# A change to a kernel

A Trainium2 kernel in raw Bass. Each change is traced through the code before it is run; then its result is given, and at the end why.

## The inputs

From the reference program:

~~~python
D_MODEL = 1024
BATCH = 1
SEQ = 256
DEPTH = 1
POOL_WIDTH = D_MODEL // 2
POOL_WINDOWS = (2, 4, 8, 16)
POOL_GROUPS = len(POOL_WINDOWS)
POOL_GC = POOL_WIDTH // POOL_GROUPS
HEAD_DIM = 64
ATTN_HEADS = (D_MODEL // 2) // HEAD_DIM
ATTN_WIDTH = ATTN_HEADS * HEAD_DIM
MOBA_BLOCK = 256
MOBA_TOPK = 3
QUERY_CHUNK = 64
ROPE_THETA = 500000.0
ROT_DIM = HEAD_DIM // 4
N_BRANCH = 2
IN_WIDTH = 2 * POOL_WIDTH + 4 * ATTN_WIDTH + N_BRANCH * D_MODEL
EPS = 1e-6
DEPTH_2 = 2
CHUNK = 64
Q_BLOCK = 128
N_HEADS_SB = 8
N_HEADS_DIFF = 4
N_HEADS_CHUNK = D_MODEL // HEAD_DIM
D_SB = N_HEADS_SB * HEAD_DIM
D_DIFF = N_HEADS_DIFF * 2 * HEAD_DIM
D_MIX = D_SB + D_DIFF
D_IN_EVEN = 3 * D_SB + 3 * D_DIFF
ROT_DIM_2 = HEAD_DIM // 4
LEFT_CHUNKS = 8
BAND = (LEFT_CHUNKS + 1) * CHUNK
REL_CLIP = 128
N_REL = 2 * REL_CLIP + 1
D_FF_DENSE = 2816
N_EXPERTS = 8
TOP_K = 2
D_FF_EXPERT = 3584
RMS_EPS = 1e-6
N_EVEN = (DEPTH_2 + 1) // 2
N_ODD = DEPTH_2 // 2
F32 = jnp.float32
DEPTH_3 = 2
def setup_inputs(seed=0):
    out = dict(first_inputs(seed))
    for name, value in second_inputs(seed + 1).items():
        if name != "x":
            out[name + "_2"] = value
    for name, value in third_inputs(seed + 2).items():
        if name != "x":
            out[name + "_3"] = value
    return out
def setup_inputs(seed=0):
    import zlib
    import numpy as np
    out = dict(_drawn_inputs(seed))
    spreads = {}
    factors = {'b_ada': 2.69,
     'ev_q_norm_2': 3.016,
     'od_attn_norm_2': 2.671,
     'od_q_norm_2': 3.609,
     'od_k_norm_2': 3.009,
     'nsa_pe_k_3': 64.0,
     'nsa_pe_v_3': 4.875,
     'norm_g_3': 3.029,
     'nsa_w_ck1_3': 4.294,
     'nsa_w_ck2_3': 4.076}
    for name, (base, spread) in spreads.items():
        noise = np.random.default_rng([zlib.crc32(name.encode()), seed]).standard_normal(out[name].shape)
        drawn = base * np.exp(spread * noise) if base else spread * noise
        out[name] = jnp.asarray(drawn.astype(out[name].dtype))
    for name, factor in factors.items():
        out[name] = (out[name] * factor).astype(out[name].dtype)
    return out
~~~

## The kernel

This version passes the check below. Parts that the changes do not touch are left out, as marked.

~~~python
from contextlib import ExitStack
import numpy as np
import concourse.bass as bass
from concourse import mybir
F32 = mybir.dt.float32
F32R = mybir.dt.float32r
BF16 = mybir.dt.bfloat16
I32 = mybir.dt.int32
ALU = mybir.AluOpType
ACT = mybir.ActivationFunctionType
AX = mybir.AxisListType
S = 256
TT = S // 128
D = 1024
KD = D // 128
# ... lines 16 to 29 left out
CPAD = 32
# ... lines 31 to 44 left out
SM = {}
# ... lines 46 to 63 left out
    end = (np.arange(128) % CPAD) * 16 + 31
# ... lines 65 to 83 left out
def build(nc, t):
    ctx = ExitStack()
    with ctx:
# ... lines 87 to 91 left out
        XTH = sb("XTH", [128, KD, S], F32R)
        XTL = sb("XTL", [128, KD, S], F32R)
        HTH = sb("HTH", [128, 4, S], F32R)
        HTL = sb("HTL", [128, 4, S], F32R)
        P = sb("P", [128, TT, 5120])
        QT = sb("QT", [128, 8, S])
        KT = sb("KT", [128, 8, S])
        O = sb("O", [128, TT, D])
# ... lines 100 to 105 left out
        half = sb("half", [128, 2])
# ... lines 107 to 122 left out
        bank = [ctx.enter_context(nc.psum_tensor(f"bank{b}", [128, 512], F32)) for b in range(8)]
        E = [scr[:, 384 * i:384 * i + 384] for i in range(3)]
        E_KEYS, E_COLS = KT[:, 4:6, :].rearrange("p a s -> p (a s)")[:, 0:384], P[:, 0, 512:896]
        PT = [scr[:, 1152:1536], scr[:, 1536:1920]]
# ... lines 127 to 141 left out
        def kcols(w, c0, n, k0=0, nk=KD):
# ... lines 143 to 186 left out
        c_out2 = rows_of(w["ev_w_out_2"], 0, KD)
        ff = [(512 * i, min(512, F_DENSE - 512 * i)) for i in range(-(-F_DENSE // 512))]
        NF = len(ff)
        c_gate, c_up, c_down = [None] * NF, [None] * NF, [None] * NF
        for f, (c0, n) in enumerate(ff):
# ... lines 192 to 239 left out
        consumed = sem("consumed")
# ... lines 241 to 244 left out
        def beyond(n, count):
            end = n + 1
# ... lines 247 to 261 left out
        dve_chain = sem("dve_chain")
        act_chain = sem("act_chain")
        turn_ready, turn_act, turn_dve = sem("turn_ready"), sem("turn_act"), sem("turn_dve")
        proj_act = sem("proj_act")
# ... lines 266 to 272 stand in the diff
                self.items, self.n, self.split = items, -(-len(items) // 2), split
                self.b, self.ba, self.bd = base["turn"], base["turn_act"], base["turn_dve"]
                self.na = self.n if split else (self.n + 1) // 2
                self.nd = self.n if split else self.n // 2
                base["turn"] += self.n
                base["turn_act"] += self.na
                base["turn_dve"] += self.nd
            def pe(self, pe, ready=lambda i: None, first=0, end=None):
                for i in range(first, self.n if end is None else end):
                    ready(i)
                    if i >= 4 and self.split:
                        pe.wait_ge(turn_dve, self.bd + i - 3)
                    elif i >= 4:
                        pe.wait_ge(turn_dve if i % 2 else turn_act, (self.bd if i % 2 else self.ba) + (i - 4) // 2 + 1)
                    for j, (src, _, _) in enumerate(self.items[2 * i:2 * i + 2]):
                        for tt in range(TT):
                            last = nc.tensor.transpose(self.at(i)[:, j * S + tt * 128:j * S + tt * 128 + 128],
                                                       src(tt), ident[:, :])
                    last.then_inc(turn_ready, 1)
            def act(self, act, first=0, end=None):
                for i in range(first, self.n if end is None else end, 1 if self.split else 2):
# ... lines 294 to 297 left out
                    last.then_inc(turn_act, 1)
            def dve(self, dve, first=0, end=None):
                for i in range(first if self.split else 1, self.n if end is None else end, 1 if self.split else 2):
                    if self.split:
                        dve.wait_ge(turn_act, self.ba + i + 1)
                    else:
                        dve.wait_ge(turn_ready, self.b + i + 1)
                    for j, (_, dest, scale) in enumerate(self.items[2 * i:2 * i + 2]):
                        src = self.at(i)[:, j * S:j * S + S]
                        if self.split:
                            last = nc.vector.scalar_tensor_tensor(out=dest[1], in0=src, scalar=1.0 if scale is None else scale,
                                                                  in1=dest[0].bitcast(F32), op0=ALU.mult, op1=ALU.subtract)
                        elif scale is None:
                            last = nc.vector.tensor_copy(dest, src)
                        else:
                            last = nc.vector.tensor_scalar(dest, src, scale, None, ALU.mult)
                    last.then_inc(turn_dve, 1)
            def at(self, i):
                return bank[self.banks[i % len(self.banks)]]
            def wait(self, eng):
                eng.wait_ge(turn_act, self.ba + self.na)
                if self.nd:
# ... lines 320 to 325 stand in the diff
                self.n = len(self.groups)
                self.b, self.ba, self.bd = base["turn"], base["turn_act"], base["turn_dve"]
                self.na, self.nd = (self.n + 1) // 2, self.n // 2
                base["turn"] += self.n
                base["turn_act"] += self.na
                base["turn_dve"] += self.nd
            def pe(self, pe, first=0, end=None):
                for i in range(first, self.n if end is None else end):
                    key, srcs, _, _ = self.groups[i]
                    if i >= 4:
                        pe.wait_ge(turn_dve if i % 2 else turn_act, (self.bd if i % 2 else self.ba) + (i - 4) // 2 + 1)
                    for j, src in enumerate(srcs):
                        for tt in range(TT):
                            at_ = j * S + (1 - tt if key else tt) * 128
                            last = nc.tensor.transpose(bank[4 + i % 4][:, at_:at_ + 128], src(tt), ident[:, :])
                    last.then_inc(turn_ready, 1)
            def act(self, act, first=0, end=None):
                for i in range(first, self.n if end is None else end, 2):
# ... lines 344 to 346 left out
                    nc.scalar.activation(dest, src, ACT.Copy, scale=how).then_inc(turn_act, 1)
            def dve(self, dve, first=0, end=None):
                for i in range(first + 1, self.n if end is None else end, 2):
                    key, _, dest, how = self.groups[i]
                    src = bank[4 + i % 4][:, :]
                    dve.wait_ge(turn_ready, self.b + i + 1)
                    nc.vector.tensor_scalar(dest, src, how, None, ALU.mult).then_inc(turn_dve, 1)
            def wait(self, eng):
                eng.wait_ge(turn_act, self.ba + self.na)
                eng.wait_ge(turn_dve, self.bd + self.nd)
            def wait_queries(self, eng):
                eng.wait_ge(turn_act, self.ba + 2)
                eng.wait_ge(turn_dve, self.bd + 2)
        def three(out, x, wt, k, start, stop, check=False):
# ... lines 361 to 363 left out
        class Project:
# ... lines 365 to 371 left out
            def pe(self, pe, operand, beside={}, late=None):
                by_parts = self.by_parts
                steps = [(c, part) for part in range(2) for c in range(by_parts)]
                steps += [(c, part) for c in range(by_parts, len(self.jobs)) for part in range(len(self.jobs[c][0]))]
                for c, part in steps:
                    chunks, width, _, _ = self.jobs[c]
                    if part == 0 and c in beside:
                        beside[c]()
                    if part == 0 and c >= max(2, by_parts):
                        pe.wait_ge(proj_act, self.ba + c - 1)
                    n, k0, nk = chunks[part]
                    if (c, part) in beside:
                        beside[c, part]()
                    wt = take(pe, n)
                    if c == self.narrow:
                        self.columns(pe, wt)
                        continue
                    order = [(tt, k) for tt in range(TT) for k in range(nk)]
                    if c == 0:
                        order = [(tt, k) for k in range(nk) for tt in range(TT)]
                    for tt, k in order:
                        if (c, part, tt) in beside and k == 0:
                            beside[c, part, tt]()
                        if late and c == 0 and tt == 0 and k0 + k == 2:
                            late()
                        if c == 0 and tt == 0:
                            operand.wait_tiles(pe, k0 + k + 1)
                        last = three(self.out(c, tt)[:, 0:width], self.lhs(k0 + k, tt), wt, k,
                                     k0 + k == 0, k0 + k == KD - 1, check=True)
                    last.then_inc(consumed, 1)
            def columns(self, pe, wt):
# ... lines 403 to 407 left out
                last.then_inc(consumed, 1)
# ... lines 409 to 418 left out
            def narrow_act(self, act, n):
# ... lines 420 to 424 left out
                last.then_inc(proj_act, 1)
            def act(self, act, beside={}, during={}):
                for c, (chunks, width, dest, func) in enumerate(self.jobs):
# ... lines 428 to 431 left out
                    if c == self.narrow:
                        nc.scalar.activation(self.tall, bank[2 * c % 4][0:width, 0:S], ACT.Copy).then_inc(tall_set, 1)
                    else:
# ... lines 435 to 438 left out
                        last.then_inc(proj_act, 1)
                    if c in beside:
                        beside[c]()
            def dve(self, dve, beside={}, during={}):
                for c, (chunks, _, _, _) in enumerate(self.jobs):
                    split_until(dve, beyond(chunks[-1][0], SPLIT - 1))
                    if c in during:
                        during[c]()
                    if c in beside:
                        dve.wait_ge(proj_act, self.ba + c + 1)
                        beside[c]()
            def wait(self, eng):
                eng.wait_ge(proj_act, self.ba + len(self.jobs))
        class OutProduct:
            def __init__(self, chunks, lhs, outs=None, part_ps=None):
# ... lines 454 to 460 stand in the diff
                        late()
                    if operand:
                        operand.wait_tiles(pe, k0 + nk - (0 if operand.n > 2 else self.chunks[0][1]))
                    wt = take(pe, n)
                    closing = closes and n == self.chunks[-1][0]
                    order = [(k, half, tt) for k in range(nk) for tt in range(TT) for half in range(2)]
                    if closing:
# ... lines 468 to 473 stand in the diff
                        if late and late_k and n == self.chunks[1][0] and (k, half, tt) == (late_k, 0, 0):
                            late()
                        if closing and k == 0 and PARTS.index((half, tt)) in between:
                            between[PARTS.index((half, tt))]()
                        cut = [x[:, :, half * 512:half * 512 + 512] for x in wt]
                        last = three(self.outs(half, tt)[:, :], self.lhs(k0 + k, tt), cut, k,
                                     first and k0 + k == 0, last_ and k0 + k == total - 1, check=True)
                        if closing and k == nk - 1 and (half, tt) != PARTS[-1]:
                            last.then_inc(self.part_ps, 1)
                    last.then_inc(consumed, 1)
            def early_splits(self, eng):
                split_until(eng, beyond(self.chunks[-1][0], SPLIT - 2))
            def splits(self, eng):
                split_until(eng, beyond(self.chunks[-1][0], SPLIT - 1))
            def wait(self, eng):
                used(eng, self.chunks[-1][0])
        class Attention:
            def __init__(self, units, dv, bias, finish, pe_mask=None, bias_ready=None, fourth=E_COLS, spare_ready=None):
                self.spare_ready = spare_ready
                self.units, self.dv, self.bias, self.finish = units, dv, bias, finish
# ... lines 494 to 501 stand in the diff
            def scores(self, pe, p):
                pair_ = (2 * p, 2 * p + 1)
# ... lines 504 to 507 left out
                if self.pe_mask:
                    for i in pair_:
                        nc.tensor.matmul(self.score_bank(i)[:, 0:384], identb[:, :], self.pe_mask[:, :], start=True, stop=False,
                                         skip_group_check=True)
                for t0, (a, n) in enumerate(((0, 128), (128, 256))):
                    for i in pair_:
                        q, k, _ = self.units[i]
                        last = nc.tensor.matmul(self.score_bank(i)[:, a:a + n], q[:, a:a + 128], k[:, 128 - 128 * t0:256],
                                                start=not self.pe_mask, stop=True, skip_group_check=True)
# ... lines 517 to 532 stand in the diff
                nc.tensor.matmul(bank[g % 2 * 2][:, o], p[:, 0:128], v(0), start=True, stop=True,
                                 skip_group_check=True)
                nc.tensor.matmul(bank[g % 2 * 2 + 1][:, o], p[:, 128:256], v(1), start=True, stop=False,
# ... lines 536 to 542 stand in the diff
                        self.scores(pe, p)
                    for a in range(2):
                        if 1 <= p <= N:
# ... lines 546 to 555 stand in the diff
                    act.wait_ge(maxed, self.u + i + 1)
                    if uu == 0 and g >= 2:
                        act.wait_ge(grouped, self.g + g - 1)
                    for t0, (a, n) in enumerate(((0, 128), (128, 256))):
                        e = self.E[i % 4][:, a:a + n]
# ... lines 561 to 566 stand in the diff
                dve.wait_ge(scored, self.u + i + 1)
                if i >= 4:
                    dve.wait_ge(turned, self.u + i - 3)
# ... lines 570 to 575 left out
            def copy(self, dve, j):
                dve.wait_ge(turned, self.u + j + 1)
                if j >= 2:
                    dve.wait_ge(valued, self.u + j - 1)
                nc.vector.tensor_copy(PT[j % 2], bank[6 + j % 2][:, 0:384]).then_inc(copied, 1)
            def dve(self, dve, early=None, gate=None):
                N, G = len(self.units) // 2, self.G
# ... lines 583 to 588 stand in the diff
                for p in range(N + 3):
                    for a in range(2):
                        if p < N:
                            self.highest(dve, 2 * p + a)
# ... lines 593 to 599 stand in the diff
                    if p in due:
                        g, tiles_ = due[p]
                        if 0 in tiles_:
                            dve.wait_ge(valued, self.u + (g + 1) * G)
                            link(dve, nc.vector.reciprocal(rr[:, :, 0:G], rs[:, g % 2, :, 0:G]))
                        self.finish(dve, g, tiles_)
            def wait(self, eng):
                eng.wait_ge(grouped, self.g + len(self.units) // self.G)
# ... lines 608 to 619 left out
        def head(h, first=0, key=None):
# ... lines 621 to 628 left out
        xt = lambda kt, tt: (XTH[:, kt, tt * 128:tt * 128 + 128], XTL[:, kt, tt * 128:tt * 128 + 128])
# ... lines 630 to 632 left out
        x_ready, squared, x_half, y_half, x_done, o_copied, out_ps = (
            sem("norm_" + x) for x in ("x", "squared", "half", "y_half", "done", "copied", "out_ps"))
# ... lines 635 to 646 left out
        C = vec[:, VEC_ROWS["c"][0]:VEC_ROWS["c"][0] + 8]
# ... lines 648 to 662 left out
        TA1 = Transposes([(lambda tt, k=k: O[:, tt, k * 128:k * 128 + 128], xt_dest(4 + k), None) for k in range(4)],
                         split=True)
        gated1 = sem("gated1")
        AUP1 = OutProduct(c_aup, lambda kt, tt: xt(4 + kt, tt), lambda half, tt: bank[4 + 2 * half + tt], up_ps)
        merged = sem("merged")
        TM1 = Transposes([(lambda tt, k=k: P[:, tt, 3072 + k * 128:3200 + k * 128], xt_dest(k), None) for k in range(8)],
                         split=True)
        OUT1 = OutProduct(c_out1, xt)
        gfin_in, gfin2_in = sem("gfin_in"), sem("gfin2_in")
        GAIN = KT[:, 4:8, :].rearrange("p k s -> p (k s)")
# ... lines 673 to 683 stand in the diff
                    last = nc.vector.tensor_tensor(O[:, tt, g * 512:g * 512 + 512].rearrange("p (u d) -> p u d", d=DH),
                                                   get().bank_of(g, tt), per_head(tt, 8, DH), ALU.mult)
                if 1 in tiles_:
                    last.then_inc(grouped, 1)
# ... lines 688 to 692 left out
        def masked(i, t0):
# ... lines 694 to 712 left out
        def diff_finish(dve, g, tiles_):
# ... lines 714 to 721 left out
            last.then_inc(grouped, 1)
            dve.wait_ge(grouped, A2.g + g + 1)
# ... lines 724 to 730 left out
                    last = nc.vector.tensor_copy(O[:, tt, 0:512], bank[tt][:, :])
                last.then_inc(st_done, 1)
        A2 = Attention([(*head(u, first=4), values(2560 + 128 * (u // 2), 128)) for u in range(8)], 128,
# ... lines 734 to 740 stand in the diff
        ht = lambda kt, tt: (HTH[:, kt, tt * 128:tt * 128 + 128], HTL[:, kt, tt * 128:tt * 128 + 128])
        DOWN = [OutProduct(c_down[f], ht) for f in range(NF)]
        HID = P[:, 0, 0:2048].rearrange("p (f t n) -> p f t n", f=2, t=TT)
# ... lines 744 to 747 left out
        T4 = Transposes(normed(("od_attn", 0), X), split=True)
        P4 = Project([(c_in3[i], 512, pcol(512 * i, 512), ACT.Copy) for i in range(6)], xt, scale=0)
# ... lines 750 to 755 left out
        A4 = Attention([(*head(h), values(2048 + 64 * h, 64)) for h in range(16)], 64, rel_bias,
                       plain_finish(lambda: A4), bias_ready=rel_ready)
        TO4, OUT4 = halves_out(c_out3)
# ... lines 759 to 767 left out
        at_ = [0]
# ... lines 769 to 825 left out
        def c_bias(i, t0):
            at_ = (4096 if i < 8 else 1024) + 256 * (i % 4)
            return P[:, (i % 8) // 4, at_ + 128 * (1 - t0):at_ + 256]
        def gate_half(dve, signal, half_):
            o = O[:, :, half_ * 512:half_ * 512 + 512]
            nc.vector.tensor_tensor(o, o, P[:, :, 3072 + half_ * 512:3584 + half_ * 512], ALU.mult).then_inc(signal, 1)
        def c_ready(dve, i):
            if i % 8 == 0:
# ... lines 834 to 840 stand in the diff
        TO6, OUT6 = halves_out(c_out4)
        T7 = Transposes(normed(("norm3", 8), X), split=True)
        P7 = Project([(c_in5[i], 512, pcol(in5_order[i], 512), ACT.Copy) for i in range(5)]
                     + [(c_g5, 48, pcol(2560, 48), ACT.Sigmoid)]
                     + [(c_z5[i], 512, pcol(3072 + 512 * i, 512), ACT.Silu) for i in range(2)], xt, scale=0,
# ... lines 846 to 861 left out
        KCT = scr[:, 1152:1408].rearrange("p (g a c) -> p g a c", g=4, a=2)
        VCB = scr[:, 1408:1664]
# ... lines 864 to 870 stand in the diff
                    dve.wait_ge(w_added, 2 * (g - 1))
                link(dve, nc.vector.tensor_tensor(rr[:, :, :], rr[:, :, :], gates, ALU.mult))
            for tt in tiles_:
                nc.vector.tensor_tensor(weighted(g, tt).rearrange("p (u d) -> p u d", d=DH), A7.bank_of(g, tt),
                                        per_head(tt, 8, DH), ALU.mult).then_inc(w_made, 1)
            if 1 in tiles_:
                dve.wait_ge(w_made, 2 * g + 2)
                dve.sem_inc(grouped, 1)
        def weighted(g, tt):
            return P[:, tt, 4096 + 512 * (g % 2):4608 + 512 * (g % 2)]
        w_made, w_added = sem("w_made"), sem("w_added")
# ... lines 882 to 892 stand in the diff
        out_set, out_sent = sem("out_set"), sem("out_sent")
        counts = {"dve": 0, "act": 0, "pool": 0}
# ... lines 895 to 907 left out
        def reach(eng, signal, count, n, per_tile=MOE_CHUNKS):
            eng.wait_ge(signal, moe_tiles[eng.engine] * per_tile + count if after_moe(n) else count)
# ... lines 910 to 913 left out
        def accumulate(dve, n):
            kind, h, k0, nk = ada[n]
            acc = ADA_GATE if kind == "gate" else ADA_SUM[kind, h]
            last_ = kind != "gate" and k0 + nk == (4 if (kind, h) == ("shift", 1) else KD)
            for k in range(nk):
                wk, ck = slot_ap(n, *stream[n][1:])[:, k, :], C[:, k0 + k:k0 + k + 1]
# ... lines 920 to 930 left out
        def split_hi(act, n, nk, width):
            wh = parts(n, nk, width)[0]
            nc.scalar.activation(wh, slot_ap(n, nk, width), ACT.Copy).then_inc(hi_made, 1)
# ... lines 934 to 936 left out
        def split_until(eng, end):
            start = next_split.get(eng.engine, 0)
            limit = len(stream) if eng.engine in moe_tiles else N0
            for n in range(start, min(end, limit)):
# ... lines 941 to 947 left out
                elif n in beside_sum:
                    eng.sem_inc(lo_made, 1)
                elif n in ada:
                    eng.wait_ge(landed[n % RING], 16 * (n // RING + 1))
# ... lines 952 to 973 left out
        def scaled(eng, kind="root"):
            eng.wait_ge(ms_ready, counts[kind])
# ... lines 976 to 982 left out
        def square(act, tt, src, col0=0, to=1):
# ... lines 984 to 1001 left out
        def add_to_x(dve, seam, last_part, T, before=lambda: None, beside=lambda: None, outs=lambda half, tt: bank[2 * tt + half]):
# ... lines 1003 to 1188 left out
        def _(pool):
# ... lines 1190 to 1306 left out
            for h0 in (0, 8):
                if h0:
                    TQ6.wait(pool)
                for j in range(2):
# ... lines 1311 to 1317 stand in the diff
            pool.wait_ge(q_o, 2)
            for g in range(4):
                for tt in range(TT):
# ... lines 1321 to 1328 stand in the diff
            act.dma_start(O[0:NVEC_IN, 1, 0:128], t["vec"]).then_inc(vec_in, 16)
            act.dma_start(LATE[0:24, :], t["b_ada"].rearrange("a (r p) -> (a r) p", p=128)).then_inc(late_in, 16)
            act.dma_start(LATE[24:32, :], t["g_norm"].rearrange("a (r p) -> (a r) p", p=128)).then_inc(late_in, 16)
# ... lines 1332 to 1334 left out
            for tt in range(TT):
                nc.scalar.activation(XN[:, tt, :], X[:, tt, :], ACT.Copy, scale=stat[:, tt:tt + 1]).then_inc(xn_set, 1)
# ... lines 1337 to 1339 left out
            def x_columns(i):
# ... lines 1341 to 1346 left out
                last.then_inc(turn_act, 1)
# ... lines 1348 to 1373 left out
            for half_ in range(2):
                nc.scalar.activation(GATE[:, 512 * half_:512 * half_ + 512], bank[half_][:, :], ACT.Copy).then_inc(gate_set, 1)
# ... lines 1376 to 1586 left out
        def _(dve):
# ... lines 1588 to 2024 left out
            for tt in range(TT):
                dve.wait_ge(q_v, tt + 1)
                ov = O[:, tt, :].rearrange("p (g r d) -> p r g d", g=4, r=4)
                for b in range(2):
                    for r in range(2):
# ... lines 2030 to 2036 stand in the diff
            split_until(dve, c_out5[2][0] + 1)
            TO7[1].dve(dve)
            OUT7[0].splits(dve)
            OUT7[1].early_splits(dve)
# ... lines 2041 to 2048 left out
            for i, (half, tt) in enumerate(PARTS):
                if i < 3:
                    dve.wait_ge(out_ps, 3 * 6 + i + 1)
                else:
                    OUT7[1].wait(dve)
                at_h = slice(half * 512, half * 512 + 512)
                nc.vector.tensor_tensor(X[:, tt, at_h], OUT7[1].outs(half, tt)[:, :], X[:, tt, at_h], ALU.add).then_inc(x_half, 1)
# ... lines 2056 to 2058 left out
                nc.vector.tensor_tensor(O[:, tt, at_h], X[:, tt, at_h], GAIN[:, at_h], ALU.mult).then_inc(y_half, 1)
# ... lines 2060 to 2067 left out
        def _(pe):
# ... lines 2069 to 2072 left out
            def idle_products(b, n):
                for _ in range(n):
                    nc.tensor.matmul(bank[b][:, 0:384], identb[:, :], mask_past[:, :], start=True, stop=True,
                                     skip_group_check=True)
# ... lines 2077 to 2101 left out
            def heads1():
                pe.wait_ge(roped, 1)
                pe.wait_ge(proj_act, P1.ba + 3)
                TQ1.pe(pe)
            def differences():
                pe.wait_ge(band_in, 32)
                pe.wait_ge(proj_act, P1.ba + 4)
                TQ1.wait(pe)
                for g in range(4):
                    out = bank[4 + g // 2][:, 256 * (g % 2):256 * (g % 2) + 256]
                    nc.tensor.matmul(out, P[:, 0, g * 128:g * 128 + 128], BAND[:, g, 0:256], start=True, stop=False,
                                     skip_group_check=True)
# ... lines 2114 to 2150 left out
            def stick_scores(heads):
                for i0 in heads[::2]:
                    for i in (i0, i0 + 1):
                        nc.tensor.matmul(ST_BANK[i][:, 0:384], identb[:, :], mask_past[:, :], start=True, stop=False,
                                         skip_group_check=True)
                    for a in (0, 1):
                        for i in (i0, i0 + 1):
# ... lines 2158 to 2160 left out
                            else:
                                nc.tensor.matmul(z[:, 256:384], k[:, 0:128], q[:, 128:256], start=False, stop=True,
                                                 skip_group_check=True).then_inc(st_z, 1)
            def first_sticks():
                TS2.wait(pe)
                stick_scores(range(4))
                pe.wait_ge(proj_act, P2.ba + 5)
                stick_scores(range(4, 6))
            P2.pe(pe, T2, {(4, 1): heads2, 5: first_sticks}, late_tiles(pe, 0, T2))
            def stick_weights(heads):
                for i in heads:
# ... lines 2172 to 2174 left out
                    nc.tensor.matmul(r[:, 128:256], neg_ones[:, :], e[:, 256:384], start=False, stop=True,
                                     skip_group_check=True)
                    nc.tensor.matmul(r[:, 256:384], neg_tri[:, :], e[:, 256:384], start=False, stop=True,
                                     skip_group_check=True).then_inc(st_r, 1)
            def stick_values(heads):
                for j in heads:
# ... lines 2181 to 2185 left out
                    nc.tensor.matmul(bank[1][:, o], p[:, 256:384], v(1), start=False, stop=True,
                                     skip_group_check=True).then_inc(st_v, 1)
# ... lines 2188 to 2199 left out
            TO2[0].wait(pe)
# ... lines 2201 to 2204 left out
            TO2[1].wait(pe)
            OUT2[1].pe(pe, first=False, closes=True, between=early_tiles(pe, 1, T3))
            late3 = late_tiles(pe, 1, T3)
            def hidden(chunks, outs, n, operand=None, between=None):
                for c, k0, nk in chunks:
                    if between and k0:
                        between()
                    wt = take(pe, c)
                    order = [(tt, k) for tt in range(TT) for k in range(nk)]
                    if operand:
                        order = [(tt, k) for k in range(nk) for tt in range(TT)]
                    for tt, k in order:
                        if operand and tt == 0:
                            if k0 + k == 2:
                                late3()
                            operand.wait_tiles(pe, k0 + k + 1)
                        last = three(outs[tt][:, 0:n], xt(k0 + k, tt), wt, k, k0 + k == 0, k0 + k == KD - 1, check=True)
                    last.then_inc(consumed, 1)
# ... lines 2223 to 2229 left out
            for f, (c0, n) in enumerate(ff):
# ... lines 2231 to 2237 left out
                if f >= 1:
                    DOWN[f - 1].pe(pe, first=f == 1, last_=False,
                                   late=(lambda: turn_hidden_tiles(NF - 1)) if f == NF - 1 else None)
# ... lines 2241 to 2243 left out
            DOWN[-1].pe(pe, first=False, closes=True, between=early_tiles(pe, 2, T4))
            P4.pe(pe, T4, late=late_tiles(pe, 2, T4))
            P4.wait(pe)
# ... lines 2247 to 2255 stand in the diff
            pe.wait_ge(const_set, 11)
            for kt in range(KD):
                if kt == 4:
# ... lines 2259 to 2274 left out
            nc.tensor.matmul(bank[2][:, 8:16], past01[:, :], MASK[:, 1, :], start=False, stop=True,
                             skip_group_check=True).then_inc(pos_ps, 1)
# ... lines 2277 to 2282 left out
            with pe.Fori(0, tiles) as w:
                def product(key, k0, outs):
# ... lines 2285 to 2287 left out
                    wt = parts(n, nk, width)
# ... lines 2289 to 2297 left out
                    last.then_inc(consumed, 1)
# ... lines 2299 to 2346 left out
            def forget_sums():
# ... lines 2348 to 2353 left out
                nc.tensor.matmul(bank[4][0:16, 128:256], FL(1), ident[:, :], start=False, stop=True,
                                 skip_group_check=True).then_inc(f_c, 1)
            def queries6():
                pe.wait_ge(f_cc, 1)
                pe.wait_ge(proj_act, P6.ba + 3)
                TQ6.pe(pe, 0, 4)
            def keys6():
                pe.wait_ge(proj_act, P6.ba + 5)
                TQ6.pe(pe, 4)
            P6.pe(pe, T6, {(2, 1): lambda: P6.turn_columns(pe, 1), 4: forget_sums, 5: queries6, 6: keys6}, late6)
# ... lines 2364 to 2372 stand in the diff
                pe.wait_ge(roped, 4)
                T7.wait(pe)
# ... lines 2375 to 2380 left out
            def first_layer_part(i, j):
                pe.wait_ge(c_lo, 2 * i + j + 1)
                if i:
                    pe.wait_ge(turn_dve, TQ7.bd + 1)
                wt = take(pe, c_ck1[2 * i + j])
# ... lines 2386 to 2388 left out
                last.then_inc(consumed, 1)
            def turn_hidden(i):
                pe.wait_ge(c_s, i + 1)
                pe.wait_ge(turn_dve if i else turn_act, TQ7.bd + 2 if i else TQ7.ba + 2)
# ... lines 2393 to 2395 left out
            def second_layer(i):
                pe.wait_ge(c_hTh, i + 1)
                wt = take(pe, c_ck2[i])
# ... lines 2399 to 2403 left out
                last.then_inc(consumed, 1)
# ... lines 2405 to 2438 left out
            for tt in range(TT):
                pe.wait_ge(proj_act, P7.ba + 7 + tt)
                for r in range(4):
                    last = nc.tensor.matmul(bank[2 * tt + r // 2][:, 256 * (r % 2):256 * (r % 2) + 256],
                                            CPT[tt][:, r * 128:r * 128 + 128], VCB, start=True, stop=True, skip_group_check=True)
# ... lines 2444 to 2452 stand in the diff
    from concourse.bass_utils import run_bass_kernel_spmd
    arrays = {n: np.ascontiguousarray(inputs[n]) for n in (
# ... lines 2455 to 2474 left out
~~~

## The check

Each version is built for the chip and then run in the instruction-level simulator with its race detector on. The run must end, and the outputs must be finite and agree with the reference within bounds. A version can fail by a data race, a semaphore race, a deadlock, NaN or inf, wrong values, a read of memory that it has not written, or a refusal by the build. The simulator fills memory that was never written with NaN and refuses most reads of bytes that still belong to an earlier tile.

## Change 1, to the kernel above

~~~diff
--- before.py
+++ after.py
@@ -266,7 +266,7 @@
         tall_set, tall_turned = sem("tall_set"), sem("tall_turned")
         scored, maxed, exped, turned, copied, valued, grouped = (
             sem(x) for x in ("scored", "maxed", "exped", "turned", "copied", "valued", "grouped"))
-        base = {"turn": 0, "turn_act": 0, "turn_dve": 0, "proj_act": 0, "unit": 0, "group": 0}
+        base = {"turn": 0, "turn_act": 0, "turn_dve": 0, "proj_act": 0, "unit": 0, "group": 0, "exped": 0, "copied": 0}
         class Transposes:
             def __init__(self, items, split=False, banks=(4, 5, 6, 7)):
                 self.banks = banks
@@ -320,6 +320,8 @@
                     eng.wait_ge(turn_dve, self.bd + self.nd)
             def wait_tiles(self, eng, n):
                 eng.wait_ge(turn_dve, self.bd + -(-n // 2))
+            def wait_uppers(self, eng, n):
+                eng.wait_ge(turn_act, self.ba + -(-n // 2))
         class HeadTransposes:
             def __init__(self, queries, keys):
                 self.groups = [(False, *q) for q in queries] + [(True, *k) for k in keys]
@@ -454,7 +456,7 @@
                 self.chunks, self.lhs = chunks, lhs
                 self.outs, self.part_ps = outs or (lambda half, tt: bank[2 * tt + half]), part_ps or out_ps
             def pe(self, pe, first=True, last_=True, operand=None, closes=False, between={}, late=None, other_tokens=None,
-                   late_k=0):
+                   late_k=0, uppers=None):
                 total = self.chunks[-1][1] + self.chunks[-1][2]
                 for n, k0, nk in self.chunks:
                     if late and n == self.chunks[1][0] and not late_k:
@@ -468,6 +470,20 @@
                         order = [(k, half, tt) for half, tt in PARTS for k in range(nk)]
                     if other_tokens and n == self.chunks[0][0]:
                         order = [(k, half, tt) for tt in range(TT) for k in range(nk) for half in range(2)]
+                    if uppers:
+                        uppers.wait_tiles(pe, k0 + nk) if n != self.chunks[0][0] else uppers.wait_uppers(pe, nk)
+                    if uppers and n == self.chunks[0][0]:
+                        for x, lower in ((0, False), (1, True)):
+                            if lower:
+                                uppers.wait_tiles(pe, nk)
+                            for k, half, tt in order:
+                                at_h, out = slice(half * 512, half * 512 + 512), self.outs(half, tt)[:, :]
+                                for wk in (wt[:1] if lower else wt):
+                                    last = nc.tensor.matmul(out, self.lhs(k0 + k, tt)[x], wk[:, k, at_h], stop=False,
+                                                            start=first and not lower and k0 + k == 0 and wk is wt[0],
+                                                            skip_group_check=True)
+                        last.then_inc(consumed, 1)
+                        continue
                     for k, half, tt in order:
                         if other_tokens and n == self.chunks[0][0] and (k, half, tt) == (0, 0, 1):
                             other_tokens()
@@ -494,8 +510,11 @@
                 self.pe_mask, self.bias_ready = pe_mask, bias_ready
                 self.E = E + [fourth]
                 self.G = 512 // dv
-                self.u, self.g = base["unit"], base["group"]
+                self.u, self.g, self.x, self.c = base["unit"], base["group"], base["exped"], base["copied"]
+                self.late = len(units) - 2
                 base["unit"] += len(units)
+                base["exped"] += len(units) + 2
+                base["copied"] += self.late
                 base["group"] += len(units) // self.G
             def score_bank(self, i):
                 return bank[(2 if i // 2 == 1 else 4) + i % 2]
@@ -517,16 +536,19 @@
                         if t0:
                             last.then_inc(scored, 1)
             def turn(self, pe, j):
-                pe.wait_ge(exped, self.u + j + 1)
+                pe.wait_ge(exped, self.x + j + 1)
                 if j >= 2:
-                    pe.wait_ge(copied, self.u + j - 1)
+                    pe.wait_ge(copied, self.c + j - 1)
                 for c in range(3):
                     last = nc.tensor.transpose(bank[6 + j % 2][:, c * 128:c * 128 + 128],
                                                self.E[j % 4][:, c * 128:c * 128 + 128], ident[:, :])
                 last.then_inc(turned, 1)
             def weigh(self, pe, j):
                 g, uu = j // self.G, j % self.G
-                pe.wait_ge(copied, self.u + j + 1)
+                if j < self.late:
+                    pe.wait_ge(copied, self.c + j + 1)
+                else:
+                    pe.wait_ge(exped, self.x + j + 3)
                 if uu == 0 and g >= 2:
                     pe.wait_ge(grouped, self.g + g - 1)
                 v, p, o = self.units[j][2], PT[j % 2], slice(uu * self.dv, (uu + 1) * self.dv)
@@ -536,7 +558,7 @@
                                  skip_group_check=True)
                 nc.tensor.matmul(bank[g % 2 * 2 + 1][:, o], p[:, 256:384], v(0), start=False, stop=True,
                                  skip_group_check=True).then_inc(valued, 1)
-            def pe(self, pe, early=None, first=0):
+            def pe(self, pe, early=None, first=0, slots=(1, 2)):
                 N = len(self.units) // 2
                 for p in range(N + 2):
                     if first <= p < N:
@@ -546,10 +568,11 @@
                             self.turn(pe, 2 * (p - 1) + a)
                         if p >= 2:
                             self.weigh(pe, 2 * (p - 2) + a)
-                        if early and (p, a) in ((N, 1), (N + 1, 0)):
-                            if p == N:
+                        if early and 2 * (p - N) + a in slots:
+                            at_ = slots.index(2 * (p - N) + a)
+                            if at_ == 0:
                                 pe.wait_ge(maxed, self.u + 2 * N)
-                            early(1 - a)
+                            early(at_)
             def act(self, act):
                 for i in range(len(self.units)):
                     g, uu = i // self.G, i % self.G
@@ -561,6 +584,10 @@
                         last = nc.scalar.activation(e, e, ACT.Exp, bias=nmax[:, i % 4, t0:t0 + 1], scale=-1.0,
                                                     accum_out=rs[:, g % 2, t0, uu:uu + 1])
                     last.then_inc(exped, 1)
+                for j in (self.late, self.late + 1):
+                    act.wait_ge(turned, self.u + j + 1)
+                    act.wait_ge(valued, self.u + j - 1)
+                    nc.scalar.activation(PT[j % 2], bank[6 + j % 2][:, 0:384], ACT.Copy).then_inc(exped, 1)
             def highest(self, dve, i):
                 if self.bias_ready:
                     self.bias_ready(dve, i)
@@ -583,6 +610,8 @@
                 due = {}
                 for g in range(len(self.units) // G):
                     p = (g + 1) * G // 2 + 2
+                    if p == N - 2:
+                        p += 1
                     due[p] = (g, (0,) if p < N - 2 else (0, 1))
                     if p < N - 2:
                         due[p + 1] = (g, (1,))
@@ -593,7 +622,7 @@
                     if gate and p == N:
                         gate()
                     for a in range(2):
-                        if 1 <= p <= N:
+                        if 1 <= p < N:
                             self.copy(dve, 2 * (p - 1) + a)
                     if early and p == N:
                         early()
@@ -673,11 +702,11 @@
         GATE = QT[:, 4:8, :].rearrange("p k s -> p (k s)")
         XN = P[:, :, 3072:4096]
         LAMS = QT[:, 4, :]
-        def halves_out(chunks, scale=None):
+        def halves_out(chunks, scale=None, banks=((4, 5), (2, 3)), outs=((0, 1), (6, 7))):
             def items(i):
                 return [(src, dest, scale if i else None) for src, dest, _ in normed(None)[4 * i:4 * i + 4]]
-            return ([Transposes(items(i), split=True, banks=((4, 5), (0, 1))[i]) for i in range(2)],
-                    [OutProduct(chunks[2 * i:2 * i + 2], xt, lambda half, tt: bank[4 + 2 * half + tt]) for i in range(2)])
+            return ([Transposes(items(i), split=True, banks=banks[i]) for i in range(2)],
+                    [OutProduct(chunks[2 * i:2 * i + 2], xt, lambda half, tt: bank[outs[half][tt]]) for i in range(2)])
         def plain_finish(get):
             def finish(dve, g, tiles_):
                 for tt in tiles_:
@@ -734,7 +763,7 @@
                        masked, diff_finish, bias_ready=values_out)
         o2 = sem("o2")
         SUBLN = lam[:, 1:2]
-        TO2, OUT2 = halves_out(c_out2, SUBLN)
+        TO2, OUT2 = halves_out(c_out2, SUBLN, ((4, 5), (0, 1)), ((4, 5), (6, 7)))
         o_squared = sem("o_squared")
         T3 = Transposes(normed(("ev_ffn", 0), X), split=True)
         ffn_silu, ffn_mul, ffn_T, ffn_Th, ffn_Tl = (sem("ffn_" + x) for x in ("silu", "mul", "T", "Th", "Tl"))
@@ -834,7 +863,9 @@
                 dve.wait_ge(c_in[i // 8], 16 * 4)
         def gate6(dve):
             dve.wait_ge(grouped, A6.g + 1)
-            gate_half(dve, g6, 0)
+            for c0 in (0, 256):
+                o = O[:, :, c0:c0 + 256]
+                nc.vector.tensor_tensor(o, o, P[:, :, 3072 + c0:3328 + c0], ALU.mult).then_inc(g6, 1)
         A6 = Attention([(*head(h), values(2048 + 64 * h, 64)) for h in range(16)], 64, c_bias,
                        plain_finish(lambda: A6), pe_mask=mask_past, bias_ready=c_ready)
         g6 = sem("g6")
@@ -864,7 +895,7 @@
         CS = [O[:, 0, 512:1024], O[:, 1, 0:512]]
         CPT = [scr[:, 512 * i:512 * i + 512] for i in range(2)]
         def nsa_finish(dve, g, tiles_):
-            branch, h0 = 1 + g // 2, (g % 2) * 8
+            branch, h0 = 1 + g % 2, (g // 2) * 8
             gates = P[:, :, 2560:2608].rearrange("p t (h b) -> p t h b", b=3)[:, :, h0:h0 + 8, branch]
             if 0 in tiles_:
                 if g >= 2:
@@ -882,11 +913,8 @@
         def last_ready(dve, i):
             if i == 0:
                 dve.wait_ge(mask_set, 3)
-        def gate7(dve):
-            dve.wait_ge(w_added, 6)
-            gate_half(dve, g7, 0)
         A7 = Attention([(*head(h, key=b * 4 + h // 4), values((1792, 2304)[b] + 64 * (h // 4), 64))
-                              for b in range(2) for h in range(16)], 64, masked, nsa_finish, bias_ready=last_ready,
+                              for h0 in (0, 8) for b in range(2) for h in range(h0, h0 + 8)], 64, masked, nsa_finish, bias_ready=last_ready,
                        spare_ready=lambda pe: pe.wait_ge(q_o, 2))
         g7 = sem("g7")
         TO7, OUT7 = halves_out(c_out5)
@@ -1311,7 +1339,7 @@
                     for b in range(2):
                         rows_ = c_rows[h0 + 4 * j:h0 + 4 * j + 4, 128 * (1 - b):128 * (1 - b) + 128]
                         pool.dma_start(c_home(h0, j)[:, :, b, :], rows_.partition_broadcast(128)).then_inc(c_in[h0 // 8], 16)
-            pool.wait_ge(g6, 2)
+            pool.wait_ge(g6, 3)
             nc.gpsimd.memset(FLAT(KT), 0.0).then_inc(ones_set, 1)
             nc.gpsimd.memset(P[:, :, 3072:4096], 0.0).then_inc(ones_set, 1)
             nc.gpsimd.memset(scr[:, 1152:1664], 0.0).then_inc(ones_set, 1)
@@ -1321,8 +1349,13 @@
                     pool.wait_ge(w_made, 2 * g + tt + 1)
                     if 2 * g + tt:
                         pool.wait_ge(w_added, 2 * g + tt)
-                    o = O[:, tt, (g % 2) * 512:(g % 2) * 512 + 512]
+                    o = O[:, tt, (g // 2) * 512:(g // 2) * 512 + 512]
                     nc.gpsimd.tensor_tensor(o, o, weighted(g, tt), ALU.add).then_inc(w_added, 1)
+                if g == 1:
+                    pool.wait_ge(w_added, 4)
+                    for tt in range(TT):
+                        o = O[:, tt, 0:512]
+                        nc.gpsimd.tensor_tensor(o, o, P[:, tt, 3072:3584], ALU.mult).then_inc(g7, 1)
         N_CONST = 8
         @block.scalar
         def _(act):
@@ -2030,7 +2063,7 @@
                         src = bank[2 * tt + b][:, 256 * r:256 * r + 256].rearrange("p (g d) -> p g d", g=4)
                         last = nc.vector.tensor_copy(ov[:, 2 * r + b], src)
                 last.then_inc(q_o, 1)
-            A7.dve(dve, lambda: TO7[0].dve(dve), lambda: gate7(dve))
+            A7.dve(dve, lambda: TO7[0].dve(dve))
             A7.wait(dve)
             dve.wait_ge(w_added, 8)
             gate_half(dve, g7, 1)
@@ -2247,9 +2280,8 @@
             pe.wait_ge(roped, 3)
             TQ4.pe(pe)
             TQ4.wait(pe)
-            A4.pe(pe, lambda a: (pe.wait_ge(grouped, A4.g + 1), TO4[0].pe(pe, first=a, end=a + 1)))
-            TO4[0].wait(pe)
-            OUT4[0].pe(pe, last_=False, late=lambda: (A4.wait(pe), TO4[1].pe(pe)))
+            A4.pe(pe, lambda a: (pe.wait_ge(grouped, A4.g + 1), TO4[0].pe(pe, first=a, end=a + 1)), slots=(2, 3))
+            OUT4[0].pe(pe, last_=False, uppers=TO4[0], late=lambda: (A4.wait(pe), TO4[1].pe(pe)))
             OUT4[1].pe(pe, first=False, operand=TO4[1], closes=True, between=early_tiles(pe, 3, T5))
             late5 = late_tiles(pe, 3, T5)
             pe.wait_ge(r_lo, 1)
@@ -2364,9 +2396,8 @@
             P6.wait(pe)
             TQ6.wait(pe)
             pe.wait_ge(const_set, 11)
-            A6.pe(pe, lambda a: (pe.wait_ge(g6, 1), TO6[0].pe(pe, first=a, end=a + 1)))
-            TO6[0].wait(pe)
-            OUT6[0].pe(pe, last_=False, late=lambda: (pe.wait_ge(g6, 2), TO6[1].pe(pe)))
+            A6.pe(pe, lambda a: (pe.wait_ge(g6, a + 1), TO6[0].pe(pe, first=a, end=a + 1)), slots=(2, 3))
+            OUT6[0].pe(pe, last_=False, uppers=TO6[0], late=lambda: (pe.wait_ge(g6, 3), TO6[1].pe(pe)))
             OUT6[1].pe(pe, first=False, operand=TO6[1], closes=True, between=early_tiles(pe, 5, T7))
             late7 = late_tiles(pe, 5, T7)
             def raw_blocks():
@@ -2444,9 +2475,9 @@
                 last.then_inc(q_v, 1)
             P7.wait(pe)
             TQ7.wait(pe)
-            A7.pe(pe, lambda a: (pe.wait_ge(g7, 1), TO7[0].pe(pe, first=a, end=a + 1)))
-            TO7[0].wait(pe)
-            OUT7[0].pe(pe, last_=False, late=lambda: (pe.wait_ge(g7, 2), TO7[1].pe(pe)))
+            A7.pe(pe, lambda a: (pe.wait_ge(g7, 2), TO7[0].pe(pe, first=a, end=a + 1)))
+            pe.wait_ge(grouped, A7.g + 3)
+            OUT7[0].pe(pe, last_=False, uppers=TO7[0], late=lambda: (pe.wait_ge(g7, 3), TO7[1].pe(pe)))
             OUT7[1].pe(pe, first=False, operand=TO7[1], closes=True)
 def kernel(**inputs):
     import concourse.bacc as bacc
~~~

### Trace

1. Hunks in order.
 - `base` gains "exped" and "copied".
 - `wait_uppers` waits on turn_act.
 - `OutProduct.pe` takes `uppers`: chunk 0 multiplies the upper halves first, then the lower.
 - `Attention` gets x, c and `late`. turn and weigh are re-based. Early slots become a parameter. ACT copies the last two PT tiles, counted on exped, and the DVE copies end at p < N. A `due` entry at N-2 moves to N-1.
 - `halves_out`: TO banks (4,5) and (2,3), outs (0,1) and (6,7). TO2/OUT2 keep the old ones.
 - gate6 is in quarters (g6 total 3), and pool waits for 3.
 - A7 order becomes h0, b, h. nsa_finish and the pool columns follow. gate7 moves to pool.
 - The PE calls of A4, A6 and A7 change.

2. Semaphore counts, U=16, N=8. ACT increments exped 16 times for exps, then twice for copies, and the base adds U+2. `turn` j=15 waits x+16. `weigh` j=14 waits x+17 (first copy), and j=15 waits x+18. DVE copies at p=1..7 cover j=0..13, so copied rises by 14 = `late`. `turn` j=15 waits c+14 and `weigh` j=13 waits c+14. All are reachable and exact. The next object starts at x+18, c+14.

3. Can the ACT copies deadlock? Copy 14 waits turned u+15 and valued u+13. Copy 15 waits turned u+16 and valued u+14. turn(15) and weigh(13) both run at PE p=8, before weigh(14) at p=9. weigh(13) needs DVE copy 13, at DVE p=7 after highest(15). In A4/A6 the early transposes sit at slots 2 and 3, after weigh(14) and weigh(15). In A7 slot 1 follows turn(U-1) and weigh(U-3). DVE sits in TO[0].dve at p=N until ACT finishes its two copies and the upper writes, and neither waits on a later DVE step. No cycle.

4. PT reuse: copy 14 overwrites PT[0], last read by weigh(12); valued u+13 is its increment. The next Attention's DVE copy 0 has no valued wait, but the last finish waits valued u+U, which follows PE's use of the ACT copy. Bank 6 or 7 is rewritten only by PE after its exped waits. Both orders hold through semaphores.

5. `due`. A4/A6: g=0 gives p=6=N-2, moved to 7 with tiles (0,1); g=1 gives 10, inside range(11). A7, N=16: g=0 at 6/7, g=1 at 10/11, g=2 at 14→15, g=3 at 18, inside range(19). A2, N=4, G=4: 4 and 6, range(7), untouched. No key collides. weigh(24) at PE p=14 wants grouped g+2, produced at DVE p=11.

6. Banks of OUT4. Group 0 accumulates in 0,1 and group 1 in 2,3. OUT4[0] writes 0,1 after `grouped, A4.g + 1`, and 6,7 after weigh(15), whose exped wait proves ACT has read bank 7 (weigh(14) proves bank 6). TO4[0] writes 4,5 after maxed covers all scores. TO4[1] writes 2,3 after `A4.wait(pe)`. For A6, g6≥1 follows grouped+1 on DVE. g6≥3 needs the second-half gate, whose DVE call is left out; as that half of O comes from group 1's finish, it is taken to stand after it. For A7, groups 2 and 3 are in 0,1 and 2,3: `pe.wait_ge(grouped, A7.g + 3)` frees 0,1, and g7≥3 follows `A7.wait(dve)`, freeing 2,3.

7. The `uppers` branch. Chunk 0 (nk=2): `wait_uppers(pe, 2)` gives turn_act ≥ ba+1, the ACT write of XTH tiles 0,1. The order is k, tt, half. `start` is true only for k=0, the first weight part and the upper pass, so each of the four banks starts once. The lower pass waits turn_dve bd+1 and adds xl·wh with start False. The products are xh·wh, xh·wl and xl·wh. consumed gets one increment from the last matmul, and TensorE matmuls complete in order. Chunk 1 issues late() first, then waits turn_dve bd+2, which by the DVE wait on turn_act also covers the uppers of i=1. That replaces the removed `TO4[0].wait`. Nothing set stop before and OUT4[1] closes, so the sum is complete.

8. Do later users of banks 0,1 collide with pending outputs? T5/T7 use 4 to 7: tiles 0,1 go to 4,5, now free of outs, and tiles 2,3 go to 6,7 once half 1 is added, as earlier. P7's c=0 writes banks starting at 0 only after `operand.wait_tiles(pe, 1)`, which depends on X columns 0:256 of both tiles, hence on the adds that read banks 0 and 1. The final addition reads `OUT7[1].outs`. The seam calls of add_to_x and the body of early_tiles are left out, so their bank choice cannot be confirmed.

9. gate6: transposition pair 0 reads columns 0:256 and pair 1 reads 256:512. The waits g6 ≥ a+1 match the quarters. One later gate makes 3, and pool's wait is raised to 3.

10. A7 reorder. g=0: b0 heads 0-7, branch 1, O 0:512. g=1: b1, branch 2, same columns. g=2 and 3: heads 8-15, `(g // 2) * 512`. weighted(g) reuse waits w_added ≥ 2(g-1), still right. `masked` takes i and its body is left out; it also serves A2. Key rows and values travel with each unit.

11. Pool gate. Operands are SBUF only, legal for GpSimd. Its reads of P 3072:3584 need the SiLU writes: q_o≥2 follows q_v, whose PE step waited proj_act P7.ba+8, all eight jobs. The RAW on O is closed by w_added≥4. Is g7 a semaphore race, pool twice and DVE once? DVE increments after w_added≥8, from pool adds issued after both gates. Each Q7 core works through instructions in order, and an instruction completes only when all eight have, so the eighth add cannot complete before the gates. The wait for 2 can only be met by pool.

12. Is the final overwrite of O safe? DVE writes O after waiting out_ps, which follows PE's transposes of O, which follow g7. Ordered.

13. Weighing: no printed line fails. The riskiest new accesses are OUT7[0]'s writes into banks 0,1, closed by `pe.wait_ge(grouped, A7.g + 3)`, and into 6,7, closed by the exped waits in `weigh`. What remains open is unseen readers of the moved output banks and the body of `masked`. The forecast is that the check passes.

Verdict before the run: it passes the check (chance of passing: 82 in 100).

### Result

The version passed the check. It also gave the right result on a Trainium2 chip.

## Why change 1 passed

A near version failed with a data race:

~~~text
PsumBankConflict: PSUM bank conflict (core 0): PE WRITE(bank0) and the earlier DVE READ(bank0) both use PSUM bank 0, partitions 0-31, and nothing orders them: the earlier instruction is DVE instruction #1678 and engine PE is only synchronized with DVE instructions through #1675.
Prior Instruction I-5036 : DVE TensorTensor wait:S[dve_chain]>=165 out=[dt.float32@P_set+4096:[[10240, 128], [1, 512]]] in=[dt.float32@bank0_set:[[512, 128], [1, 512]], dt.float32@rr_set:[[16, 128], [1, 8], [0, 64]]] op=AluOpType.mult  update:S[w_made]++1
[cut]
~~~

From that version to this one:

~~~diff
--- before.py
+++ after.py
@@ -2477,4 +2477,5 @@
             TQ7.wait(pe)
             A7.pe(pe, lambda a: (pe.wait_ge(g7, 2), TO7[0].pe(pe, first=a, end=a + 1)))
+            pe.wait_ge(grouped, A7.g + 3)
             OUT7[0].pe(pe, last_=False, uppers=TO7[0], late=lambda: (pe.wait_ge(g7, 3), TO7[1].pe(pe)))
             OUT7[1].pe(pe, first=False, operand=TO7[1], closes=True)
~~~

The riskiest point is the move of `OUT7[0]`'s outputs onto banks 0, 1, 6 and 7. A7 has four groups, and group 2 accumulates in banks 0 and 1 (`bank[g % 2 * 2]`). DVE reads them in `nsa_finish`.

The last two PT copies now run on ACT, so `weigh` of units 30 and 31 waits on `exped`. The upper pass of the first chunk waits for its operand only on `turn_act`; the wait on `turn_dve` comes before the lower pass. The early transposes wait `g7` at 2, which covers groups 0 and 1. The last DVE copy PE waits for is unit 29. In `dve`, at p = 15, it precedes group 2's finish.

Without `pe.wait_ge(grouped, A7.g + 3)`, nothing puts PE after that finish. The message shows this: a PE write of bank 0 against DVE #1678, a multiply from bank0 into P at 4096 that updates `w_made`. PE was synchronized through #1675, likely copy 29, with the reciprocal and the gate multiply between them. The read is likely group 2, tt = 0.

The added line closes it, since `grouped` reaches A7.g + 3 only after both `w_made` increments of group 2. The older kernel had outputs in banks 4 to 7 and `TO7[0].wait(pe)`. The rule is in the message and the PSUM page: different engines' accesses to one bank and quadrant must be ordered.

The trace in hindsight. The forecast was right. Step 6 decided it: groups 2 and 3 sit in banks 0,1 and 2,3, and `pe.wait_ge(grouped, A7.g + 3)` frees 0,1. Step 13 names the same line.

Step 8 is false where it says "tiles 0,1 go to 4,5" and "tiles 2,3 go to 6,7". `at(i)` holds two items per bank, so tiles 0,1 share bank 4, tiles 2,3 bank 5, tiles 4,5 bank 6 and tiles 6,7 bank 7.

Left-out lines carried part of step 6 (the DVE call for A6's second gate), step 7 (the chunk size and the body of `three`), step 8 (`out` of Project, `add_to_x`, `early_tiles`) and step 10 (`masked`). The pass settles the open doubts of step 13 about readers of the moved banks and `masked`.

To carry over. When a change moves a product's outputs onto PSUM banks that an earlier phase's last groups used, and also moves copies or narrows waits that had ordered PE behind DVE, find the last DVE read of each bank and the wait that puts PE's first write after it.
